# A change to a kernel

A Trainium2 kernel in raw Bass. Each change is traced through the code before it is run; then its result is given, and at the end why.

## The inputs

From the reference program:

~~~python
D_MODEL = 1024
BATCH = 1
SEQ = 512
DEPTH = 1
GRID_W = 64
CTX_LEN = 256
N_MIXERS = 2
N_A_LAYERS = (DEPTH + N_MIXERS - 1) // N_MIXERS
N_B_LAYERS = DEPTH // N_MIXERS
POOL_WINDOWS = (2, 4, 8, 16)
POOL_GROUPS = 4
POOL_GROUP_DIM = D_MODEL // POOL_GROUPS
NA_HEADS = 16
NA_HEAD_DIM = D_MODEL // NA_HEADS
WIN_H = 8
WIN_W = 16
COL_BAND = 2 * WIN_W
D_FF = 2816
CONV_W = 3
ADA_CHUNKS = 6
EPS = 1e-6
NEG_INF = -1e30
DEPTH_2 = 2
CHUNK = 64
Q_BLOCK = 128
N_HEADS = 16
HEAD_DIM = 64
D_ATT = N_HEADS * HEAD_DIM
SSM_GROUP = 16
D_SSM = D_MODEL
N_GROUPS = D_SSM // SSM_GROUP
STATE = 64
_FF_RAW = -(-8 * D_MODEL // 3)
D_FF_2 = -(-_FF_RAW // 256) * 256
N_FOX = (DEPTH_2 + 1) // 2
N_S5 = DEPTH_2 // 2
DT_MIN = 1e-3
DT_MAX = 1e-1
_drawn_inputs = setup_inputs
def setup_inputs(seed=0):
    out = dict(first_inputs(seed))
    for name, value in second_inputs(seed + 1).items():
        if name != "x":
            out[name + "_2"] = value
    return out
def setup_inputs(seed=0):
    import zlib
    import numpy as np
    out = dict(_drawn_inputs(seed))
    spreads = {}
    factors = {'ffn_conv_b': 3.846,
     'fox_q_gain_2': 4.061,
     'fox_k_gain_2': 4.102,
     's5_lam_re_2': 200.0,
     'mix_post_gain_2': 2.757,
     'ffn_post_gain_2': 3.717,
     's5_log_dt_2': 37.28,
     's5_lam_im_2': 34.456,
     's5_b_re_2': 48.048,
     's5_b_im_2': 48.224,
     's5_c_re_2': 48.864,
     's5_c_im_2': 48.12}
    for name, (base, spread) in spreads.items():
        noise = np.random.default_rng([zlib.crc32(name.encode()), seed]).standard_normal(out[name].shape)
        drawn = base * np.exp(spread * noise) if base else spread * noise
        out[name] = jnp.asarray(drawn.astype(out[name].dtype))
    for name, factor in factors.items():
        out[name] = (out[name] * factor).astype(out[name].dtype)
    return out
~~~

## The kernel

This version passes the check below. Parts that the changes do not touch are left out, as marked.

~~~python
from contextlib import ExitStack
import numpy as np
import concourse.bass as bass
from concourse import mybir
P = 128
F32 = mybir.dt.float32
F32R = mybir.dt.float32r
BF16 = mybir.dt.bfloat16
ALU = mybir.AluOpType
ACT = mybir.ActivationFunctionType
D = 1024
T = 512
TB = T // P
KT = D // P
# ... lines 15 to 24 left out
HEADS = 16
HD = D // HEADS
QB = T // P
NEG = -1e30
BLK = 8
NBLK = T // BLK
CH = 16
# ... lines 32 to 35 left out
HALF = T
# ... lines 37 to 46 left out
LEAD = 3
# ... lines 48 to 57 left out
S_QKG = S_V + KT
S_FO = S_QKG + 3 * KT
# ... lines 60 to 72 left out
        for first in (S_DN1, S_DN2, S_DN3):
# ... lines 74 to 82 left out
LAST = 5
# ... lines 84 to 86 left out
        self.eng, self.sem, self.n = eng, sem, 0
    def add(self, ins):
        ins.then_inc(self.sem, 1)
        self.n += 1
    def settle(self):
        self.eng.wait_ge(self.sem, self.n)
def build(nc, dram, out):
    with ExitStack() as ctx:
# ... lines 95 to 102 left out
        def sb(name, shape, dt=F32):
            return at(name, shape, dt, region(int(np.prod(shape)) * (2 if dt == BF16 else 4) // 4))
        def sem(name):
            return ctx.enter_context(nc.semaphore(name))
        xt = sb("xt", [TB, D])
        h_at = region(2 * KT * T)
        hh = at("hh", [KT, T], F32R, h_at)
        hl = at("hl", [KT, T], F32R, h_at + 4 * KT * T)
# ... lines 111 to 131 left out
        eps = sb("eps", [1])
        scrap = sb("scrap", [1])
        ident = sb("ident", [P])
        blk64 = sb("blk64", [P])
        ones_f = sb("ones_f", [P])
        ident_bf = sb("ident_bf", [P], BF16)
# ... lines 138 to 146 stand in the diff
        bias_a = sb("bias_a", [TB])
        std1 = sb("std1", [TB])
        std2 = sb("std2", [TB])
        rn1 = sb("rn1", [TB])
# ... lines 151 to 166 left out
        def in_hid(name, shape, dt, col):
            assert col + int(np.prod(shape)) <= HT * 2 * T, name
            return at(name, shape, dt, hid_at + 4 * col)
# ... lines 170 to 191 left out
        scale_bc = at("scale_bc", [D], F32, scr_at)
        band_f = in_h("band_f", [3, 4, BAND], F32, 0)
        rcnt = in_h("rcnt", [4, T + 2 * PAD], F32, KT * T)
        junk_x = in_h("junk_x", [D], F32, KT * T - D)
# ... lines 196 to 207 stand in the diff
        wf_hi = in_hid("wf_hi", [KT, P], F32R, FX + 2 * T)
# ... lines 209 to 221 stand in the diff
        KW = KPAD + P
        b_raw = in_h("b_raw", [2, PAIRS, CH], F32, 0)
        r_tab = in_h("r_tab", [2, 4, P], F32, 0)
        cc = in_h("cc", [2, PAIRS, CH], F32, D)
# ... lines 226 to 252 left out
        y_dram = nc.dram_tensor("y_scratch", (KT, P, T), F32, kind="Internal").ap()
        q_dram = nc.dram_tensor("q_scratch", (KT, P, 8, P), F32, kind="Internal").ap()
        bank = [ctx.enter_context(nc.psum_tensor(f"bank{i}", [P, T], F32)) for i in range(8)]
# ... lines 256 to 267 left out
        lo_done = sem("lo_done")
        slot_mm = sem("slot_mm")
# ... lines 270 to 314 left out
        dve_own = sem("dve_own")
# ... lines 316 to 339 left out
        z_ready = sem("z_ready")
        sel_done = sem("sel_done")
        sqh_done = sem("sqh_done")
        qf_done = sem("qf_done")
        hs_mm = sem("hs_mm")
        ln_done = sem("ln_done")
        hr_done = sem("hr_done")
# ... lines 347 to 352 stand in the diff
        pt_mm = sem("pt_mm")
        pth_done = sem("pth_done")
        pt_done = sem("pt_done")
        pv_mm = sem("pv_mm")
        o_done = sem("o_done")
# ... lines 358 to 383 left out
            return bank[BANK_B[q] + b]
        def vcols(name):
            return slice(VCOL[name], VCOL[name] + KT)
        def rows(g):
# ... lines 388 to 400 stand in the diff
        def h_view(h, q, b, half):
            tiles = h[:, 4 * half:4 * half + 4, :]
            if q == 3:
                return tiles.rearrange("p k (s j) -> p k s j", s=BLK)[:, :, :, CH * b:CH * b + CH]
            return tiles[:, :, P * b:P * b + P]
        def t_view(src, q):
            if q == 3:
                return src.rearrange("p (k j s) -> p k s j", k=4, s=BLK)
            return src.rearrange("p (k t) -> p k t", k=4)
# ... lines 410 to 418 left out
        def y_read(eng, i):
# ... lines 420 to 422 left out
            src = y_dram[i].rearrange("(s c) (g j) -> g c s j", c=CH, g=8)
# ... lines 424 to 427 left out
        def _(sp):
            def ring_free(n):
                if n >= RING:
                    sp.wait_ge(slot_mm, n - RING + 1)
            def load_fm(n, src):
                ring_free(n)
                sp.dma_start(raw[:, n % RING, :], src).then_inc(raw_full[n % RING], 16)
# ... lines 435 to 637 left out
        def _(act):
            own = Tally(act, act_own)
            def hi(n):
                if n >= SLOTS:
                    return
                act.wait_ge(raw_full[n % RING], RAW_LANDED[n])
                if n < S_UP1:
                    act.wait_ge(pool_ws, n + 1)
                act.activation(w_hi[:, n % RING, :], raw[:, n % RING, :], ACT.Copy).then_inc(hi_done, 1)
# ... lines 647 to 653 left out
            def squares_a(q, n_last):
                act.wait_ge(slot_mm, n_last + 1)
                for b in range(TB):
                    if b >= 2:
                        act.wait_ge(sqa_done, TB * q + b - 1)
                    act.activation(junk[:, b % 2, :], bank_a(q, b)[:, :], ACT.Square,
                                   scale=1 / 32, accum_out=ss_a[:, b:b + 1]).then_inc(sqa_done, 1)
            def evict_h(q, b):
                for h in range(2):
                    act.wait_ge(t_mm, 8 * q + 2 * b + h + 1)
                    src = bank_a(q, 2 * (b % 2) + h)[:, :]
                    act.activation(h_view(hh, q, b, h), t_view(src, q), ACT.Copy).then_inc(hh_done, 1)
            def boundary(q, first):
                for b in range(TB):
# ... lines 668 to 672 left out
                    act.activation(junk[:, b % 2, :], bank_b(q, b)[:, :], ACT.Square,
                                   scale=1 / 32, accum_out=ss_b[:, b:b + 1]).then_inc(sqb_done, 1)
# ... lines 675 to 691 left out
                    own.add(act.activation(junk_h[:, :], xt[:, b, :], ACT.Square, scale=1 / 32,
                                           accum_out=ss_x[:, b:b + 1]))
# ... lines 694 to 701 left out
            def out_half(q, b):
                act.wait_ge(t_mm, 8 * q + 2 * b + 1)
                src = bank_a(q, 2 * (b % 2))[:, :]
                act.activation(of[:, 0:4, P * b:P * b + P], src.rearrange("p (k t) -> p k t", k=4), ACT.Copy)\
                   .then_inc(of_act, 1)
            def conv_up(first, f, base):
                for j in range(HT):
# ... lines 709 to 713 left out
                    for s in range(2):
# ... lines 715 to 717 left out
                        act.activation(scr[:, 2 * s, :], bank[base + (2 * j + s) % 4][:, :], ACT.Identity,
                                       scale=convw[:, j, 4 * s + 1:4 * s + 2],
                                       bias=convw[:, j, 4 * s + 3:4 * s + 4]).then_inc(conv_mid, 1)
                    act.wait_ge(tap_done, 2 * j + 1)
                    act.activation(scr[:, 1, :], scr[:, 0, :], ACT.Gelu_apprx_tanh).then_inc(act_done, 1)
            def silu_up(first, f, base):
                for j in range(HT):
                    n = first + 2 * j
                    hi(n + LEAD)
                    act.wait_ge(slot_mm, n + 1)
# ... lines 728 to 731 left out
            def store_tables(i, b0):
# ... lines 733 to 737 left out
                for t in range(2):
                    act.activation(w1_new[:, t, :, :].rearrange(flat), bank[b0 + t][:, :], ACT.Copy).then_inc(w1_done, 1)
# ... lines 740 to 744 left out
            def down(q, first, t0=None):
                for idx in range(DNS):
# ... lines 747 to 751 left out
                    act.wait_ge(slot_mm, first + idx + 1)
# ... lines 753 to 760 left out
            def s5_small_functions(part):
                if part == 1:
                    act.wait_ge(s5_small, 16 * 12)
                    act.activation(s5s[:, 3, :], s5s[:, 2, :], ACT.Exp).then_inc(s5_act, 1)
                if part == 2:
                    act.wait_ge(s5_par, 1)
                    act.activation(s5s[:, 6, :], s5s[:, 4, :], ACT.Exp).then_inc(s5_act, 1)
# ... lines 768 to 771 left out
            def startup():
# ... lines 773 to 782 left out
                act.activation(vec_t[0:ADA_B, :], bank[0][0:ADA_B, 0:P], ACT.Copy).then_inc(vec_done, 1)
                act.wait_ge(xt_done, 2 * TB)
                for b in range(TB):
                    own.add(act.activation(junk_x[:, :], xt[:, b, :], ACT.Square, scale=1 / 32,
                                           accum_out=ss_x[:, b:b + 1]))
                    own.settle()
                act.activation(std2[:, :], ss_x[:, :], ACT.Sqrt, bias=eps[:, 0:1]).then_inc(std_x, 1)
                act.wait_ge(r_x, 1)
                act.wait_ge(xf_mm, 2 * TB)
                for b in range(TB):
                    act.activation(u[:, b, :], xt[:, b, :], ACT.Copy, scale=rn2[:, b:b + 1]).then_inc(xr_done, 1)
                act.wait_ge(band_done, 1)
                act.activation(band_hi[:, :, :, :], band_f[:, :, :, :], ACT.Copy).then_inc(bandh_done, 1)
                bc_copy(0, gpost, 2)
                bc_copy(1, gpre, 4)
                for n in range(2):
                    hi(S_POOL + n)
                act.wait_ge(bc_mm, 2)
                for b in range(TB):
                    act.wait_ge(u_done, b + 1)
                    act.activation(u_hi[:, b, :], u[:, b, :], ACT.Copy).then_inc(uh_done, 1)
                act.wait_ge(bandl_done, 1)
                for k in range(KT):
                    act.wait_ge(win_mm, k + 1)
                    act.activation(hh[:, k, :], bank[k][:, :], ACT.Copy).then_inc(vh_done, 1)
                bc_copy(2, gpost, 0)
                squares_a(0, S_POOL)
# ... lines 810 to 827 stand in the diff
                    src = (bank_b(1, b) if f == 0 else bank_a(1, b))[:, :].rearrange("p (j c) -> p j c", j=4)
                    act.activation(vo_hi[:, 4 * f + 1:4 * f + 5, P * b:P * b + P], src, ACT.Copy).then_inc(vv_hi, 1)
            def fox():
                for idx in range(KT):
                    hi(S_V + idx + LEAD)
                    if idx == 4:
                        act.wait_ge(wf_in, 16 * 8)
                        act.activation(wf_hi[:, :, :], wf_raw[:, :, :], ACT.Copy).then_inc(wf_split, 1)
# ... lines 836 to 839 left out
                act.wait_ge(z_ready, 1)
                lz = cums[0:CR, :]
                own.add(act.activation(lz, f_z[0:CR, :], ACT.Abs))
                own.settle()
                own.add(act.activation(lz, lz, ACT.Exp, scale=-1.0))
                own.settle()
                act.activation(lz, lz, ACT.Ln, bias=1.0).then_inc(f_act, 1)
# ... lines 847 to 886 stand in the diff
                squares_a(2, S_FO + 3)
                hi(S_UP2)
                boundary(2, S_UP2)
            def evict_u(i):
                act.wait_ge(slot_mm, S_S5I + i + 1)
                act.activation(us[:, i, :], bank[4 + i % 2][:, :], ACT.Copy).then_inc(ut_done, 1)
# ... lines 893 to 904 left out
            def high_y(i):
                act.wait_ge(y_in[i % 4], 16 * BLK * (i // 4 + 1))
                act.activation(hh[:, i, :], yfm[:, i, :], ACT.Copy).then_inc(yh_done, 1)
            def gate(m):
                act.wait_ge(slot_mm, S_GLU + m + 1)
# ... lines 910 to 969 left out
        def _(dve):
            own = Tally(dve, dve_own)
            def lo(n):
                if n >= SLOTS:
                    return
                dve.wait_ge(hi_done, n + 1)
                dve.tensor_tensor(w_lo[:, n % RING, :], raw[:, n % RING, :], w_hi[:, n % RING, :].bitcast(F32),
                                  ALU.subtract).then_inc(lo_done, 1)
# ... lines 978 to 993 left out
            def low_h(q, b):
                for h in range(2):
                    dve.wait_ge(hh_done, 8 * q + 2 * b + h + 1)
                    src = bank_a(q, 2 * (b % 2) + h)[:, :]
                    dve.tensor_tensor(h_view(hl, q, b, h), t_view(src, q), h_view(hh, q, b, h).bitcast(F32),
                                      ALU.subtract).then_inc(hl_done, 1)
            def out_half(q, b):
                dve.wait_ge(t_mm, 8 * q + 2 * b + 2)
                src = bank_a(q, 2 * (b % 2) + 1)[:, :]
                dve.tensor_copy(of[:, 4:8, P * b:P * b + P], src.rearrange("p (k t) -> p k t", k=4)).then_inc(of_dve, 1)
            def boundary(q, first):
                dve.wait_ge(ya_done, TB * (q + 1))
                for b in range(TB):
# ... lines 1007 to 1037 left out
                    for h in range(2):
                        cols = slice(HALF * h, HALF * h + HALF)
# ... lines 1040 to 1051 left out
            def two_dots(b):
                for t in range(2):
                    wt = ada[:, b, t * D:(t + 1) * D]
                    dot = dve.tensor_tensor_reduce(wt, wt, csil[:, :], 1.0, 0.0, ALU.mult, ALU.add,
                                                   accum_out=dots[:, 2 * b + t:2 * b + t + 1])
# ... lines 1057 to 1101 left out
            def silu_up(first, f, base):
                for j in range(HT):
# ... lines 1104 to 1106 left out
                    dve.wait_ge(slot_mm, n + 2)
# ... lines 1108 to 1128 left out
            def start_tables(t0):
                dve.wait_ge(slot_mm, S_DN1 if t0 == 0 else S_DN2)
# ... lines 1131 to 1171 left out
            def down(q, first, t0=None):
                if t0 is not None:
                    start_tables(t0)
                for idx in range(DNS):
                    lo(first + idx + LEAD)
                    if t0 is not None:
# ... lines 1178 to 1181 left out
                                tables(t0 + t)
                    if idx == DNS - TAIL:
                        break
                    if idx == HALF_DN - 1:
# ... lines 1186 to 1233 stand in the diff
                    cols = slice(P * b, P * b + P)
                    src = (bank_b(1, b) if f == 0 else bank_a(1, b))[:, :].rearrange("p (j c) -> p j c", j=4)
                    dve.tensor_tensor(vo_lo[:, 4 * f + 1:4 * f + 5, cols], src,
                                      vo_hi[:, 4 * f + 1:4 * f + 5, cols].bitcast(F32), ALU.subtract).then_inc(vv_done, 1)
            def forget():
                dve.wait_ge(f_mm, 1)
                z, lf, one, c = f_z[0:CR, :], f_lf[0:CR, :], f_one[0:CR, :], cums[0:CR, :]
                dve.tensor_scalar(z, bank[3][0:CR, :], bf_col[0:CR, 0:1], None, ALU.add).then_inc(z_ready, 1)
                own.add(dve.memset(one, 1.0))
                dve.wait_ge(z_ready, 1)
                ts(lf, z, 0.0, None, ALU.min)
                dve.wait_ge(f_act, 1)
                tt(lf, lf, c, ALU.subtract)
# ... lines 1247 to 1249 left out
                own.add(dve.tensor_copy(c_tab[0:CR, :], z))
# ... lines 1251 to 1255 left out
            def fox():
                own.add(dve.memset(bf_col[:, :], 0.0))
                dve.wait_ge(slot_mm, S_V)
                dve.memset(wf_raw[:, :, :], 0.0).then_inc(wf_zero, 1)
                own.add(dve.tensor_scalar(qk_gain[:, 0:1], vec[:, QK_GAIN:QK_GAIN + 1], HD ** -0.5, None, ALU.mult))
                own.add(dve.tensor_copy(qk_gain[:, 1:2], vec[:, QK_GAIN + 1:QK_GAIN + 2]))
                tt(selcol[0:CR, :], ident[0:CR, 0:HEADS], ident[0:CR, 2 * HEADS:3 * HEADS], ALU.add)
                for c in (HD, HD + 2 * HEADS):
                    tt(selcol[0:CR, :], selcol[0:CR, :], ident[0:CR, c:c + HEADS], ALU.add)
                dve.tensor_copy(sel[0:CR, :, :], selcol[0:CR, :].unsqueeze(2).to_broadcast([CR, HEADS, P]))\
                   .then_inc(sel_done, 1)
                for idx in range(KT):
                    lo(S_V + idx + LEAD)
                    if idx == 4:
                        dve.wait_ge(wf_split, 1)
                        dve.tensor_tensor(wf_lo[:, :, :], wf_raw[:, :, :], wf_hi[:, :, :].bitcast(F32), ALU.subtract)\
                           .then_inc(wf_split, 1)
                    if idx == 5:
                        values_low(0)
                values_low(1)
                forget()
                for i in range(-1, KT):
# ... lines 1278 to 1313 stand in the diff
                lo(S_UP2)
                boundary(2, S_UP2)
            def recurrence(i):
                p, x = i % 2, xs[:, i % 4, :, :, :].rearrange("p t r j -> p t (r j)")
# ... lines 1318 to 1329 left out
                own.add(dve.tensor_tensor(same[:, 1, :], same[:, 1, :], cross[:, 1, :], ALU.subtract))
                own.settle()
                for t in range(2):
                    for r in range(4):
                        cols = slice(NBLK * r, NBLK * r + NBLK)
# ... lines 1335 to 1346 left out
            def gate(m):
# ... lines 1348 to 1353 left out
                dve.tensor_tensor(z_lo[:, m, :], z, z_hi[:, m, :].bitcast(F32), ALU.subtract).then_inc(z_done, 1)
# ... lines 1355 to 1371 left out
            def startup():
# ... lines 1373 to 1385 left out
                dve.reciprocal(rn2[:, :], std2[:, :]).then_inc(r_x, 1)
# ... lines 1387 to 1450 left out
        def _(pool):
# ... lines 1452 to 1591 left out
        def _(pe):
            def passes(dst, w_h, w_l, r_h, r_l, first, last):
                pe.matmul(dst, w_h, r_h, start=first, stop=False, skip_group_check=True)
                pe.matmul(dst, w_h, r_l, start=False, stop=False, skip_group_check=True)
                return pe.matmul(dst, w_l, r_h, start=False, stop=last, skip_group_check=True)
            def fm_part(n, dst, rh, rl, k0, k1):
                s = n % RING
                for k in range(k0, k1):
                    mm = passes(dst, w_hi[:, s, P * k:P * k + P], w_lo[:, s, P * k:P * k + P], rh[:, k, :], rl[:, k, :],
                                k == 0, k == KT - 1)
                return mm
            def fm_slot(n, dst, rh, rl):
                pe.wait_ge(lo_done, n + 1)
                fm_part(n, dst, rh, rl, 0, KT).then_inc(slot_mm, 1)
# ... lines 1606 to 1611 left out
            def transpose_block(q, b):
                for h in range(2):
# ... lines 1614 to 1626 left out
                    for k in range(4):
                        cols = slice(P * (4 * h + k), P * (4 * h + k) + P)
                        src = xt[:, b, cols] if q == LAST else htok[:, b % 2, cols]
# ... lines 1630 to 1650 left out
            def half_fm(q, n, dst, half, k0, k1):
                s = n % RING
                def part(t):
# ... lines 1654 to 1744 left out
            def half_slot(n, idx, banks, before):
                pe.wait_ge(lo_done, n + 1)
# ... lines 1747 to 1751 left out
                mm.then_inc(slot_mm, 1)
            def startup():
# ... lines 1754 to 1764 left out
                pe.transpose(bank[0][0:ADA_B, 0:P], vec[:, 0:ADA_B], ident[:, :]).then_inc(vec_mm, 1)
# ... lines 1766 to 1770 left out
                for blk in range(TB):
# ... lines 1772 to 1775 left out
                    for k in range(KT):
                        cols = slice(P * k, P * k + P)
# ... lines 1778 to 1785 left out
                pe.wait_ge(lo_done, S_POOL + 1)
                for b in range(TB):
                    mm = pool_slot(0, b, bank_a(0, b)[:, :])
                mm.then_inc(slot_mm, 1)
                pe.wait_ge(lo_done, S_POOL + 2)
# ... lines 1791 to 1794 left out
                pe.sem_inc(slot_mm, 1)
# ... lines 1796 to 1800 left out
            def pool_slot(s, b, dst):
                cols = slice(P * b, P * b + P)
                for g in range(2):
                    for k in range(2):
                        w = slice(2 * P * (2 * g + k), 2 * P * (2 * g + k) + 2 * P)
                        mm = passes(dst[:, 2 * P * g:2 * P * g + 2 * P], hh[:, 4 * s + 2 * g + k, cols],
# ... lines 1807 to 1852 stand in the diff
                pe.wait_ge(vv_done, TB)
                for k in range(KT):
# ... lines 1855 to 1866 stand in the diff
                    kk = 2 * idx + k
                    for b in blocks:
                        mm = tm_part(n, k, b, bank_a(2, b)[:, :], vo_hi[:, kk, :], vo_lo[:, kk, :], kk == 0, kk == KT - 1)
                return mm
            def fox():
                def value_part(idx, k, blocks):
                    f, kk = idx // 4, 2 * (idx % 4) + k
                    for b in blocks:
                        dst = (bank_b(1, b) if f == 0 else bank_a(1, b))[:, :]
                        mm = tm_part(S_V + idx, k, b, dst, hh[:, kk, :], hl[:, kk, :], kk == 0, kk == KT - 1)
                    return mm
                pe.wait_ge(lo_done, S_V + 1)
# ... lines 1879 to 1882 left out
                pe.wait_ge(lo_done, S_V + 2)
# ... lines 1884 to 1887 left out
                for idx in range(2):
                    value_part(idx, 0, (2, 3))
                    value_part(idx, 1, (2, 3)).then_inc(slot_mm, 1)
                for idx in range(2, KT):
                    pe.wait_ge(lo_done, S_V + idx + 1)
                    value_part(idx, 0, range(TB))
                    value_part(idx, 1, range(TB)).then_inc(slot_mm, 1)
                forget_logits()
                for i in range(-1, KT):
                    n = S_QKG + 3 * (i + 1)
                    nxt = i + 1 if i + 1 < KT else None
                    if i == 0:
# ... lines 1900 to 1952 stand in the diff
                p = i % 2
                pe.wait_ge(ub_in[i % 2], 16 * (i // 2 + 1))
                pe.wait_ge(w1_in[p], 16 * (i // 2 + 1))
# ... lines 1956 to 1988 left out
            def glu_part(ms, k0, k1):
                pe.wait_ge(y_done, k1)
                for m in ms:
                    if k0 == 0:
                        pe.wait_ge(lo_done, S_GLU + m + 1)
# ... lines 1994 to 2000 left out
                    if k1 == KT:
                        mm.then_inc(slot_mm, 1)
            def s5():
# ... lines 2004 to 2032 left out
                for idx in range(4):
                    n = S_S5O + idx
                    pe.wait_ge(lo_done, n + 1)
# ... lines 2036 to 2124 left out
~~~

## The check

Each version is built for the chip and then run in the instruction-level simulator with its race detector on. The run must end, and the outputs must be finite and agree with the reference within bounds. A version can fail by a data race, a semaphore race, a deadlock, NaN or inf, wrong values, a read of memory that it has not written, or a refusal by the build. The simulator fills memory that was never written with NaN and refuses most reads of bytes that still belong to an earlier tile.

## Change 1, to the kernel above

~~~diff
--- before.py
+++ after.py
@@ -138,9 +138,9 @@
         causal = sb("causal", [P], BF16)
         qk_gain = sb("qk_gain", [2])
         bf_col = sb("bf_col", [1])
-        nmax = sb("nmax", [QB])
-        rsum = sb("rsum", [QB])
-        rinv = sb("rinv", [QB])
+        nmax = sb("nmax", [2 * QB])
+        rsum = sb("rsum", [2 * QB])
+        rinv = sb("rinv", [2 * QB])
         ss_a = sb("ss_a", [TB])
         ss_b = sb("ss_b", [TB])
         ss_x = sb("ss_x", [TB])
@@ -196,12 +196,17 @@
         band_hi = at("band_hi", [3, 4, BAND], F32R, whi_at + 4 * 2 * SW)
         band_lo = at("band_lo", [3, 4, BAND], F32R, raw_at + 4 * 2 * SW)
         NP_ = P * QB * (QB + 1) // 2
-        prob = in_hid("prob", [NP_], F32, 0)
-        pt_hi = in_hid("pt_hi", [NP_], F32R, NP_)
-        pt_lo = in_hid("pt_lo", [NP_], F32R, 2 * NP_)
-        vo_hi = in_hid("vo_hi", [KT + 1, T], F32R, 4 * D)
-        vo_lo = in_hid("vo_lo", [KT + 1, T], F32R, 4 * D + 9 * T)
-        FX = 4 * D + 18 * T
+        prob = in_hid("prob", [2, NP_], F32, 0)
+        pt_hi = in_hid("pt_hi", [2, NP_], F32R, 2 * NP_)
+        pt_lo = in_hid("pt_lo", [2, NP_], F32R, 4 * NP_)
+        f_z = in_hid("f_z", [T], F32, 0)
+        f_lf = in_hid("f_lf", [T], F32, T)
+        f_one = in_hid("f_one", [T], F32, 2 * T)
+        cums = in_hid("cums", [T], F32, 3 * T)
+        VX = 6 * NP_
+        vo_hi = in_hid("vo_hi", [KT + 1, T], F32R, VX)
+        vo_lo = in_hid("vo_lo", [KT + 1, T], F32R, VX + 9 * T)
+        FX = VX + 18 * T
         qk = in_hid("qk", [4, T], F32R, FX)
         qf = in_hid("qf", [2, T], F32, FX + 4 * T)
         wf_raw = in_hid("wf_raw", [KT, P], F32, FX)
@@ -209,13 +214,8 @@
         wf_lo = in_hid("wf_lo", [KT, P], F32R, FX + 4 * T)
         gsig = in_hid("gsig", [2, T], F32, FX + 6 * T)
         sq = in_hid("sq", [2, T], F32, FX + 8 * T)
-        hr = in_hid("hr", [2, T], F32, FX + 10 * T)
-        c_tab = in_hid("c_tab", [T], F32R, FX + 12 * T)
-        cums = in_hid("cums", [T], F32, FX + 13 * T)
-        f_z = in_hid("f_z", [T], F32, FX + 14 * T)
-        f_lf = in_hid("f_lf", [T], F32, FX + 15 * T)
-        f_one = in_hid("f_one", [T], F32, FX + 16 * T)
-        s_p = in_hid("s_p", [T], F32, FX + 17 * T)
+        hr = in_hid("hr", [2, T], F32, FX + 8 * T)
+        c_tab = in_hid("c_tab", [T], F32R, FX + 10 * T)
         sel = at("sel", [HEADS, P], F32R, scr_at)
         QW = NPW * CH
         KPAD = (BLK - 1) * CH
@@ -347,6 +347,7 @@
         qk_done = sem("qk_done")
         g_done = sem("g_done")
         s_mm = sem("s_mm")
+        s_bank = sem("s_bank")
         mx_done = sem("mx_done")
         exp_done = sem("exp_done")
         p_done = sem("p_done")
@@ -388,13 +389,25 @@
             return slice(STATE * (g % 2), STATE * (g % 2) + STATE)
         def by_half(g):
             return 4 * (g % 2) + g // 2
-        S_AT = [bank[2][:, 0:P], bank[3][:, 0:2 * P], bank[2][:, P:4 * P], bank[4][:, :]]
+        def s_at(h, qb):
+            return (bank[4 + h][:, 0:P], bank[6][:, 2 * P * h:2 * P * h + 2 * P], bank[4 + h][:, P:4 * P],
+                    bank[2 + h][:, :])[qb]
+        def t_at(h, kb):
+            return (bank[2 + h][:, :], bank[4 + h][:, 0:3 * P], bank[6][:, 2 * P * h:2 * P * h + 2 * P],
+                    bank[4 + h][:, 3 * P:4 * P])[kb]
+        def row_at(h, qb):
+            at_ = h if qb == 3 else 2 + 3 * h + qb
+            return slice(at_, at_ + 1)
+        WIDE, REST = [(0, 3), (1, 3)], [(0, 2), (1, 2), (0, 1), (1, 1), (0, 0), (1, 0)]
         P_AT = [0, P, 3 * P, 6 * P]
-        T_AT = [bank[5][:, :], bank[6][:, 0:3 * P], bank[3][:, 2 * P:4 * P], bank[6][:, 3 * P:4 * P]]
         PT_AT = [0, 4 * P, 8 * P, 7 * P]
-        T_PARTS = [(bank[3][:, 2 * P:4 * P], 8 * P, 2 * P), (bank[5][:, :], 0, 4 * P), (bank[6][:, :], 4 * P, 4 * P)]
-        PV_BANK = bank[7]
-        HS_BANK = [bank[5], bank[6]]
+        HS_BANK = [bank[7], bank[1]]
+        def pv_bank(jj, h):
+            return bank[7] if h == 0 else bank[1 if jj + 1 < KT else 5]
+        def t_parts(pt):
+            return [(bank[2][:, :], pt[:, 0, 0:4 * P]), (bank[3][:, :], pt[:, 1, 0:4 * P]),
+                    (bank[4][:, :], pt[:, 0, 4 * P:8 * P]), (bank[5][:, :], pt[:, 1, 4 * P:8 * P]),
+                    (bank[6][:, :].rearrange("p (h c) -> p h c", h=2), pt[:, :, 8 * P:10 * P])]
         CR = HD + 3 * HEADS
         def table_bank(q, t):
             return BANK_B[q] if t < 2 else 4 - BANK_B[q]
@@ -810,18 +823,24 @@
                 bc_copy(3, gpre, 4)
                 bc_copy(4, gsh, 6)
                 boundary(0, S_UP1)
-            def attend_exp(hd):
-                act.wait_ge(mx_done, hd + 1)
-                for qb in range(QB):
-                    w = P * (qb + 1)
-                    act.activation(prob[:, P_AT[qb]:P_AT[qb] + w], S_AT[qb], ACT.Exp,
-                                   bias=nmax[:, qb:qb + 1], accum_out=rsum[:, qb:qb + 1]).then_inc(exp_done, 1)
-            def attend_pt(hd):
-                act.wait_ge(pt_mm, hd + 1)
-                if hd:
-                    act.wait_ge(pv_mm, hd)
-                for b, c, w in T_PARTS:
-                    act.activation(pt_hi[:, c:c + w], b, ACT.Copy).then_inc(pth_done, 1)
+            def attend_exp(jj):
+                for part, heads in enumerate((WIDE, REST)):
+                    act.wait_ge(mx_done, 2 * jj + part + 1)
+                    for h, qb in heads:
+                        r = row_at(h, qb)
+                        act.activation(prob[:, h, P_AT[qb]:P_AT[qb] + P * (qb + 1)], s_at(h, qb), ACT.Exp,
+                                       bias=nmax[:, r], accum_out=rsum[:, r]).then_inc(exp_done, 1)
+            def attend_pt(jj):
+                if jj:
+                    act.wait_ge(pv_mm, jj)
+                for t, (src, dst) in enumerate(t_parts(pt_hi)):
+                    act.wait_ge(pt_mm, 5 * jj + t + 1)
+                    act.activation(dst, src, ACT.Copy).then_inc(pth_done, 1)
+            def head_scale(nxt, t):
+                act.wait_ge(hs_mm, 2 * nxt + t + 1)
+                act.activation(hr[:, t, :], HS_BANK[t][:, :], ACT.Ln, bias=eps[:, 0:1]).then_inc(ln_done, 1)
+                act.wait_ge(ln_done, 2 * nxt + t + 1)
+                act.activation(hr[:, t, :], hr[:, t, :], ACT.Exp, scale=-0.5).then_inc(hr_done, 1)
             def values_out(f, n):
                 act.wait_ge(slot_mm, n + 1)
                 for b in range(TB):
@@ -847,40 +866,29 @@
                 for i in range(-1, KT):
                     n = S_QKG + 3 * (i + 1)
                     nxt = i + 1 if i + 1 < KT else None
-                    if i >= 1:
-                        attend_pt(2 * i - 1)
                     if i >= 0:
-                        attend_exp(2 * i)
+                        attend_exp(i)
                     hi(n + LEAD)
                     if nxt is not None:
                         act.wait_ge(slot_mm, n + 1)
                         if nxt:
-                            act.wait_ge(hs_mm, 2 * nxt)
+                            act.wait_ge(qk_done, 2 * nxt)
                         act.activation(sq[:, 0, :], bank[0][:, :], ACT.Square).then_inc(sqh_done, 1)
-                    if i >= 0:
-                        attend_pt(2 * i)
+                    hi(n + 1 + LEAD)
                     if nxt is not None:
-                        hi(n + 1 + LEAD)
+                        head_scale(nxt, 0)
                         act.wait_ge(slot_mm, n + 2)
                         act.activation(sq[:, 1, :], bank[1][:, :], ACT.Square).then_inc(sqh_done, 1)
-                    else:
-                        hi(n + 1 + LEAD)
                     if i >= 0:
-                        attend_exp(2 * i + 1)
+                        attend_pt(i)
                     if nxt is not None:
+                        head_scale(nxt, 1)
                         hi(n + 2 + LEAD)
-                        for t in range(2):
-                            act.wait_ge(hs_mm, 2 * nxt + t + 1)
-                            act.activation(hr[:, t, :], HS_BANK[t][:, :], ACT.Ln, bias=eps[:, 0:1]).then_inc(ln_done, 1)
-                        for t in range(2):
-                            act.wait_ge(ln_done, 2 * nxt + t + 1)
-                            act.activation(hr[:, t, :], hr[:, t, :], ACT.Exp, scale=-0.5).then_inc(hr_done, 1)
                         act.wait_ge(slot_mm, n + 3)
                         if nxt >= 2:
-                            act.wait_ge(o_done, 2 * (nxt - 1))
+                            act.wait_ge(o_done, nxt - 1)
                         act.activation(gsig[:, nxt % 2, :], bank[0][:, :], ACT.Sigmoid).then_inc(g_done, 1)
                         act.preload_act_table_set("natural_log_exp_and_others")
-                attend_pt(2 * KT - 1)
                 prime(ACT.Sqrt)
                 for idx in range(5, KT):
                     hi(S_FO + idx)
@@ -1186,48 +1194,51 @@
                         early_half(q)
                 lo(first + DNS)
                 boundary(q, first + DNS)
-            def head_out(jj, head):
-                r = slice(HD * head, HD * head + HD)
-                dve.wait_ge(pv_mm, 2 * jj + head + 1)
+            def head_out(jj):
+                dve.wait_ge(pv_mm, jj + 1)
                 dve.wait_ge(g_done, jj + 1)
-                own.add(dve.tensor_tensor(s_p[r, :], PV_BANK[r, :], gsig[r, jj % 2, :], ALU.mult))
-                own.settle()
-                own.add(dve.tensor_copy(vo_hi[r, jj, :], s_p[r, :]))
-                own.settle()
-                dve.tensor_tensor(vo_lo[r, jj, :], s_p[r, :], vo_hi[r, jj, :].bitcast(F32), ALU.subtract)\
-                   .then_inc(o_done, 1)
-            def row_max(hd):
-                dve.wait_ge(s_mm, hd + 1)
-                for qb in (3, 0, 2, 1):
-                    own.add(dve.tensor_reduce(rinv[:, qb:qb + 1], S_AT[qb], mybir.AxisListType.X, ALU.max))
-                own.settle()
-                dve.tensor_scalar(nmax[:, :], rinv[:, :], -1.0, None, ALU.mult).then_inc(mx_done, 1)
-            def normalize(hd):
-                dve.wait_ge(exp_done, QB * (hd + 1))
-                own.add(dve.reciprocal(rinv[:, :], rsum[:, :]))
-                own.settle()
-                for qb in range(QB):
-                    pr = prob[:, P_AT[qb]:P_AT[qb] + P * (qb + 1)]
-                    dve.tensor_scalar(pr, pr, rinv[:, qb:qb + 1], None, ALU.mult).then_inc(p_done, 1)
-            def pt_split(hd):
-                for t, (b, c, w) in enumerate(T_PARTS):
-                    dve.wait_ge(pth_done, 3 * hd + t + 1)
-                    dve.tensor_tensor(pt_lo[:, c:c + w], b, pt_hi[:, c:c + w].bitcast(F32), ALU.subtract)\
-                       .then_inc(pt_done, 1)
+                z = gsig[:, jj % 2, :]
+                for h in range(2):
+                    r = slice(HD * h, HD * h + HD)
+                    own.add(dve.tensor_tensor(z[r, :], pv_bank(jj, h)[r, :], z[r, :], ALU.mult))
+                own.settle()
+                own.add(dve.tensor_copy(vo_hi[:, jj, :], z))
+                own.settle()
+                dve.tensor_tensor(vo_lo[:, jj, :], z, vo_hi[:, jj, :].bitcast(F32), ALU.subtract).then_inc(o_done, 1)
+            def row_max(jj):
+                for part, heads in enumerate((WIDE, REST)):
+                    dve.wait_ge(s_mm, 2 * jj + part + 1)
+                    for h, qb in heads:
+                        own.add(dve.tensor_reduce(rinv[:, row_at(h, qb)], s_at(h, qb), mybir.AxisListType.X, ALU.max))
+                    own.settle()
+                    r = slice(0, 2) if part == 0 else slice(2, 8)
+                    dve.tensor_scalar(nmax[:, r], rinv[:, r], -1.0, None, ALU.mult).then_inc(mx_done, 1)
+            def normalize(jj):
+                for part, heads in enumerate((WIDE, REST)):
+                    dve.wait_ge(exp_done, 2 * QB * jj + (2 if part == 0 else 2 * QB))
+                    r = slice(0, 2) if part == 0 else slice(2, 8)
+                    own.add(dve.reciprocal(rinv[:, r], rsum[:, r]))
+                    own.settle()
+                    for h, qb in heads:
+                        pr = prob[:, h, P_AT[qb]:P_AT[qb] + P * (qb + 1)]
+                        dve.tensor_scalar(pr, pr, rinv[:, row_at(h, qb)], None, ALU.mult).then_inc(p_done, 1)
+            def pt_split(jj):
+                for t, ((src, hi_), (_, lo_)) in enumerate(zip(t_parts(pt_hi), t_parts(pt_lo))):
+                    dve.wait_ge(pth_done, 5 * jj + t + 1)
+                    dve.tensor_tensor(lo_, src, hi_.bitcast(F32), ALU.subtract).then_inc(pt_done, 1)
             def copy_qk(nxt, t, n):
                 dve.wait_ge(sqh_done, 2 * nxt + t + 1)
                 dve.tensor_copy(qf[:, t, :], bank[t][:, :]).then_inc(qf_done, 1)
-            def make_qk(nxt):
-                for t in range(2):
-                    dve.wait_ge(qf_done, 2 * nxt + t + 1)
-                    dve.wait_ge(hr_done, 2 * nxt + t + 1)
-                    own.add(dve.scalar_tensor_tensor(qf[:, t, :], qf[:, t, :], qk_gain[:, t:t + 1], hr[:, t, :],
-                                                     ALU.mult, ALU.mult))
-                    own.settle()
-                    own.add(dve.tensor_copy(qk[:, 2 * t, :], qf[:, t, :]))
-                    own.settle()
-                    dve.tensor_tensor(qk[:, 2 * t + 1, :], qf[:, t, :], qk[:, 2 * t, :].bitcast(F32), ALU.subtract)\
-                       .then_inc(qk_done, 1)
+            def make_qk(nxt, t):
+                dve.wait_ge(qf_done, 2 * nxt + t + 1)
+                dve.wait_ge(hr_done, 2 * nxt + t + 1)
+                own.add(dve.scalar_tensor_tensor(qf[:, t, :], qf[:, t, :], qk_gain[:, t:t + 1], hr[:, t, :],
+                                                 ALU.mult, ALU.mult))
+                own.settle()
+                own.add(dve.tensor_copy(qk[:, 2 * t, :], qf[:, t, :]))
+                own.settle()
+                dve.tensor_tensor(qk[:, 2 * t + 1, :], qf[:, t, :], qk[:, 2 * t, :].bitcast(F32), ALU.subtract)\
+                   .then_inc(qk_done, 1)
             def values_low(f):
                 for b in range(TB):
                     dve.wait_ge(vv_hi, TB * f + b + 1)
@@ -1278,36 +1289,24 @@
                     n = S_QKG + 3 * (i + 1)
                     nxt = i + 1 if i + 1 < KT else None
                     if i >= 1:
-                        pt_split(2 * i - 1)
+                        head_out(i - 1)
                     if i >= 0:
-                        row_max(2 * i)
+                        row_max(i)
                     lo(n + LEAD)
                     if i >= 0:
-                        normalize(2 * i)
-                    if i >= 1:
-                        head_out(i - 1, 1)
+                        normalize(i)
                     if nxt is not None:
                         copy_qk(nxt, 0, n)
-                    if i >= 0:
-                        pt_split(2 * i)
                     lo(n + 1 + LEAD)
                     if nxt is not None:
+                        make_qk(nxt, 0)
                         copy_qk(nxt, 1, n + 1)
-                    if i == KT - 1:
-                        row_max(2 * i + 1)
-                        head_out(i, 0)
-                        normalize(2 * i + 1)
-                    elif i >= 0:
-                        head_out(i, 0)
-                        row_max(2 * i + 1)
+                    if i >= 0:
+                        pt_split(i)
+                    if nxt is not None:
                         lo(n + 2 + LEAD)
-                        normalize(2 * i + 1)
-                    else:
-                        lo(n + 2 + LEAD)
-                    if nxt is not None:
-                        make_qk(nxt)
-                pt_split(2 * KT - 1)
-                head_out(KT - 1, 1)
+                        make_qk(nxt, 1)
+                head_out(KT - 1)
                 for idx in range(5, KT):
                     lo(S_FO + idx)
                 early_half(2)
@@ -1807,46 +1806,50 @@
                                     hl[:, 4 * s + 2 * g + k, cols], w_hi[:, s, w], w_lo[:, s, w],
                                     g == 0 and k == 0, g == 1 and k == 1)
                 return mm
-            def scores(jj, head):
-                hd = 2 * jj + head
-                r = slice(HD * head, HD * head + HD)
-                cr = slice(HD * head, HD * head + 3 * HEADS)
+            def score_ops(jj, h, qb):
+                r, cr = slice(HD * h, HD * h + HD), slice(HD * h, HD * h + 3 * HEADS)
+                w, dst, qs = P * (qb + 1), s_at(h, qb), slice(P * qb, P * qb + P)
+                yield pe.matmul(dst, qk[r, 0, qs], qk[r, 2, 0:w], start=True, stop=False)
+                yield pe.matmul(dst, qk[r, 0, qs], qk[r, 3, 0:w], start=False, stop=False)
+                yield pe.matmul(dst, qk[r, 1, qs], qk[r, 2, 0:w], start=False, stop=False)
+                yield pe.matmul(dst, sel[cr, 2 * jj + h, :], c_tab[cr, 0:w], start=False, stop=False)
+                yield pe.matmul(dst[:, w - P:w], ident_bf[:, :], causal[:, :], start=False, stop=True)
+            def two_scores(jj, qb0, qb1):
+                for first, second in zip(score_ops(jj, 0, qb0), score_ops(jj, 1, qb1)):
+                    pass
+                return second
+            def scores(jj):
                 pe.wait_ge(qk_done, 2 * jj + 2)
-                if hd:
-                    pe.wait_ge(exp_done, QB * hd)
-                for qb in (3, 0, 2, 1):
-                    if qb == 1 and hd:
-                        pe.wait_ge(pt_done, 3 * (hd - 1) + 1)
-                    w = P * (qb + 1)
-                    dst, qs = S_AT[qb], slice(P * qb, P * qb + P)
-                    pe.matmul(dst, qk[r, 0, qs], qk[r, 2, 0:w], start=True, stop=False)
-                    pe.matmul(dst, qk[r, 0, qs], qk[r, 3, 0:w], start=False, stop=False)
-                    pe.matmul(dst, qk[r, 1, qs], qk[r, 2, 0:w], start=False, stop=False)
-                    pe.matmul(dst[:, w - P:w], ident_bf[:, :], causal[:, :], start=False, stop=False)
-                    mm = pe.matmul(dst, sel[cr, hd, :], c_tab[cr, 0:w], start=False, stop=True)
-                mm.then_inc(s_mm, 1)
-            def transposes(jj, head):
-                hd = 2 * jj + head
-                pe.wait_ge(p_done, QB * (hd + 1))
-                if hd:
-                    pe.wait_ge(pt_done, 3 * hd)
-                if head and jj + 1 < KT:
-                    pe.wait_ge(ln_done, 2 * (jj + 1) + 2)
-                for kb in range(QB):
+                if jj:
+                    pe.wait_ge(pt_done, 5 * jj)
+                two_scores(jj, 3, 3).then_inc(s_mm, 1)
+                two_scores(jj, 2, 1).then_inc(s_bank, 1)
+                two_scores(jj, 0, 2)
+                pe.wait_ge(s_bank, jj + 1)
+                two_scores(jj, 1, 0).then_inc(s_mm, 1)
+            def transposes(jj):
+                pe.wait_ge(p_done, 2 * QB * (jj + 1))
+                def block_row(h, kb):
                     for qb in range(kb, QB):
-                        mm = pe.transpose(T_AT[kb][:, P * (qb - kb):P * (qb - kb) + P],
-                                          prob[:, P_AT[qb] + P * kb:P_AT[qb] + P * kb + P], ident[:, :])
-                mm.then_inc(pt_mm, 1)
-            def values(jj, head):
-                hd = 2 * jj + head
-                pe.wait_ge(pt_done, 3 * (hd + 1))
-                if hd:
-                    pe.wait_ge(o_done, hd)
-                for kb in range(QB):
-                    c, w = PT_AT[kb], T - P * kb
-                    cols = slice(P * kb, P * kb + P)
-                    mm = passes(PV_BANK[:, P * kb:T], vo_hi[:, jj + 1, cols], vo_lo[:, jj + 1, cols],
-                                pt_hi[:, c:c + w], pt_lo[:, c:c + w], kb == 0, kb == QB - 1)
+                        at_ = P_AT[qb] + P * kb
+                        mm = pe.transpose(t_at(h, kb)[:, P * (qb - kb):P * (qb - kb) + P], prob[:, h, at_:at_ + P],
+                                          ident[:, :])
+                    return mm
+                block_row(0, 0).then_inc(pt_mm, 1)
+                block_row(1, 0).then_inc(pt_mm, 1)
+                for h in range(2):
+                    block_row(h, 1)
+                    block_row(h, 3).then_inc(pt_mm, 1)
+                block_row(0, 2)
+                block_row(1, 2).then_inc(pt_mm, 1)
+            def values(jj):
+                pe.wait_ge(pt_done, 5 * (jj + 1))
+                for h in range(2):
+                    for kb in range(QB):
+                        c, w = PT_AT[kb], T - P * kb
+                        cols = slice(P * kb, P * kb + P)
+                        mm = passes(pv_bank(jj, h)[:, P * kb:T], vo_hi[:, jj + 1, cols], vo_lo[:, jj + 1, cols],
+                                    pt_hi[:, h, c:c + w], pt_lo[:, h, c:c + w], kb == 0, kb == QB - 1)
                 mm.then_inc(pv_mm, 1)
             def forget_logits():
                 pe.wait_ge(wf_split, 2)
@@ -1855,12 +1858,9 @@
                     mm = passes(bank[3][:, :], wf_hi[:, k, :], wf_lo[:, k, :], hh[:, k, :], hl[:, k, :],
                                 k == 0, k == KT - 1)
                 mm.then_inc(f_mm, 1)
-            def head_sums(nxt):
-                if nxt == 0:
-                    pe.wait_ge(z_ready, 1)
-                for t in range(2):
-                    pe.wait_ge(sqh_done, 2 * nxt + t + 1)
-                    pe.matmul(HS_BANK[t][:, :], blk64[:, :], sq[:, t, :], start=True, stop=True).then_inc(hs_mm, 1)
+            def head_sum(nxt, t):
+                pe.wait_ge(sqh_done, 2 * nxt + t + 1)
+                pe.matmul(HS_BANK[t][:, :], blk64[:, :], sq[:, t, :], start=True, stop=True).then_inc(hs_mm, 1)
             def out_part(idx, blocks, last=False):
                 n = S_FO + idx
                 for k in range(2):
@@ -1900,53 +1900,46 @@
                         pe.wait_ge(sel_done, 3)
                         pe.wait_ge(ident_done, 2)
                     if i >= 0:
-                        scores(i, 0)
-                    if i >= 1:
-                        values(i - 1, 1)
+                        scores(i)
                     if nxt is None:
-                        pe.wait_ge(qf_done, 2 * KT)
-                        pe.wait_ge(g_done, KT)
-                        for idx in range(2):
-                            pe.wait_ge(lo_done, S_FO + idx + 1)
-                            pe.wait_ge(o_done, 4 * idx + 4)
-                            out_part(idx, (0, 1))
-                        transposes(i, 0)
-                        scores(i, 1)
-                        values(i, 0)
-                        pe.wait_ge(lo_done, S_FO + 3)
-                        pe.wait_ge(o_done, 12)
-                        out_part(2, (0, 1))
-                        transposes(i, 1)
-                        continue
+                        break
                     if nxt:
                         pe.wait_ge(g_done, nxt)
                     else:
                         pe.wait_ge(vv_done, 2 * TB)
+                        pe.wait_ge(z_ready, 1)
                     fm_slot(n, bank[0][:, :], hh, hl)
+                    pe.wait_ge(lo_done, n + 2)
+                    if nxt:
+                        pe.wait_ge(ln_done, 2 * nxt)
+                    if i >= 1:
+                        pe.wait_ge(o_done, i)
+                    fm_part(n + 1, bank[1][:, :], hh, hl, 0, 4)
+                    head_sum(nxt, 0)
+                    fm_part(n + 1, bank[1][:, :], hh, hl, 4, KT).then_inc(slot_mm, 1)
                     if i >= 0:
-                        transposes(i, 0)
-                    if nxt:
-                        pe.wait_ge(qf_done, 2 * nxt)
-                        pe.wait_ge(sqh_done, 2 * nxt)
-                    fm_slot(n + 1, bank[1][:, :], hh, hl)
-                    if i >= 0:
-                        values(i, 0)
-                        scores(i, 1)
-                    head_sums(nxt)
-                    pe.wait_ge(qf_done, 2 * nxt + 1)
+                        transposes(i)
+                    pe.wait_ge(qf_done, 2 * nxt + 2)
+                    head_sum(nxt, 1)
                     fm_slot(n + 2, bank[0][:, :], hh, hl)
                     if i >= 0:
-                        transposes(i, 1)
+                        pe.wait_ge(ln_done, 2 * nxt + 2)
+                        values(i)
                 fox_out()
             def fox_out():
-                pe.wait_ge(exp_done, 2 * KT * QB)
+                pe.wait_ge(qf_done, 2 * KT)
+                pe.wait_ge(g_done, KT)
+                pe.wait_ge(ln_done, 2 * KT)
                 for idx in range(3):
-                    out_part(idx, (2,))
-                values(KT - 1, 1)
+                    pe.wait_ge(lo_done, S_FO + idx + 1)
+                    pe.wait_ge(o_done, 2 * idx + 2)
+                    out_part(idx, (0, 1))
+                transposes(KT - 1)
+                values(KT - 1)
                 for idx in range(3):
-                    out_part(idx, (3,)).then_inc(slot_mm, 1)
+                    out_part(idx, (2, 3)).then_inc(slot_mm, 1)
                 pe.wait_ge(lo_done, S_FO + 4)
-                pe.wait_ge(o_done, 2 * KT)
+                pe.wait_ge(o_done, KT)
                 out_part(3, range(TB)).then_inc(slot_mm, 1)
                 tail(2, range(S_FO + 4, S_FO + KT), 0, KT, lambda k: vo_hi[:, k, :], lambda k: vo_lo[:, k, :])
             def states(i):
~~~

### Trace

1. Hunks in order.
   - nmax, rsum and rinv grow to 8 columns.
   - The `in_hid` layout moves. prob, pt_hi and pt_lo hold two heads, f_z/f_lf/f_one/cums sit under prob, hr lies on sq, and s_p goes.
   - Semaphore s_bank is new.
   - Bank maps: scores and transposes use banks 2 to 6, `HS_BANK = [bank[7], bank[1]]`, and pv_bank is 7 for head 0 and 1 (5 in the last trip) for head 1.
   - ACT: attend_exp and attend_pt run per pair, with a new head_scale and reordered loop.
   - DVE: head_out, row_max, normalize and pt_split run per pair, and make_qk runs per t.
   - PE: paired scores, transposes and values, a single head_sum, a reordered loop and a new fox_out.

2. Space. HT is 2816/128 = 22, so the limit is 22·2·512 = 22528 columns. NP_ = 1280, VX = 7680, FX = 7680 + 9216 = 16896, and c_tab ends at 16896 + 11·512 = 22528. It fits exactly. The three small tiles grow by 48 bytes per partition in all.

3. Does prob damage cums or f_z (columns 0 to 2047)? The first prob write follows `mx_done`, which follows row_max(0), `s_mm` and the PE wait `sel_done, 3`. DVE's forget precedes row_max and its own counts are settled there. The unprinted tail of forget is not judged. pt_hi starts at column 2560, clear of it.

4. hr over sq. `act.wait_ge(hs_mm, 2 * nxt + t + 1)` holds Ln until the matmul has read sq[t]. The next Square waits `qk_done, 2 * nxt`, so both make_qk reads of hr are over. Closed.

5. Score banks, jj = 0. The pairs are (qb3, qb3) in banks 2 and 3; (2,1) in banks 4 and 6; (0,2) in 4 and 5; (1,0) in 6 and 5. No pair shares a bank. Bank 6 gets head 1 (rows 64 on) and later head 0 (rows 0 on), different row tiles; the Trainium skill's PSUM page says such writes to one bank collide. `pe.wait_ge(s_bank, jj + 1)` stands between them. Each `start=True` falls after the bank's earlier group has ended, so cleared bits do no harm.

6. Counts. s_mm and mx_done rise 2 per pair, exp_done and p_done 8, pt_mm, pth_done and pt_done 5, pv_mm and o_done 1. normalize waits 8jj+2 and 8jj+8, matching two wide rows and six others. t_parts order is banks 2, 3, 4, 5, 6, and the five pt_mm increments finish those banks in that order. Columns agree: kb1 at 4P, kb3 at 7P, kb2 at 8P to 10P = 1280.

7. Reuse of banks 2 to 6. Transposes wait `p_done` 8(jj+1), after every exp read. Scores of the next pair wait `pt_done` 5jj, after every split read. Values wait `pt_done` 5(jj+1), and attend_pt waits `pv_mm, jj` before overwriting pt_hi. Closed.

8. Deadlock, middle trip i = 3, nxt = 4. PE scores need qk_done 8 and pt_done 15, both from trip 2. `o_done, i` = 3 comes from head_out(2), first on DVE, needing pv_mm 3 from trip 2. head_scale(4, 0) needs the head_sum placed inside the k projection, which needs only Square 0. Transposes precede the wait for qf_done 10, and copy_qk 1 precedes pt_split. ACT hi(n+4) is followed by DVE lo(n+4). In the last trip, hi(S_FO + 4) comes before attend_pt, needing a ring that need not first free S_FO. The old code likewise called it before attend_exp(15), which gated the first S_FO increment, so that constraint is unchanged. No cycle appears.

9. Banks 7 and 1 in a middle trip. values(i) writes them after ln_done 2nxt+2. In the next trip, `if i >= 1: pe.wait_ge(o_done, i)` precedes fm_part into bank 1 and head_sum into bank 7. o_done i is head_out(i-1), the reader of values(i-1). Closed for trips 1 to 6. gsig is also safe: Sigmoid for nxt waits o_done nxt-1.

10. Last trip, i = 7: PE runs scores(7), then `if nxt is None: break`, so the `o_done, i` wait of step 9 is skipped. What replaces it? fox_out waits qf_done 16, g_done 8, ln_done 16, then for idx 0 `lo_done, S_FO + 1` and `o_done, 2`, and writes blocks (0, 1) by out_part.

11. Which banks are those? The definition of bank_a and its base for q = 2 are left out. The old code wrote the same blocks after qf_done 16 and g_done 8, then used banks 5 and 6 for transposes before accumulating further into them. A base of 4 would therefore have ruined those sums, so blocks 0 and 1 are banks 0 and 1.

12. Who last used bank 1? values(6) with pv_bank(6, 1): 6+1 < 8 gives bank 1. Its reader is head_out(6), the first DVE work of trip 7: `own.add(dve.tensor_tensor(z[r, :], pv_bank(jj, h)[r, :], z[r, :], ALU.mult))` for h = 1, reported by o_done 7.

13. Does any PE wait before out_part(0) imply that read is over?
   - o_done 2 is head_out(1).
   - lo_done S_FO+1: slot S_FO is S_QKG+24, converted by lo(n+LEAD) in trip 6, where n = S_QKG+21. Trip 6, before head_out(6).
   - qf_done 16 and ln_done 16 are nxt = 7, also trip 6. g_done 8 is the Sigmoid of nxt = 7, which waited only o_done 6.
   - scores(7) waits qk_done 16 and pt_done 35, both DVE work of trip 6, and s_bank 8, PE's own.

   None reaches head_out(6). idx 1 and 2 wait o_done 4 and 6, still short of 7.

14. PE may therefore write bank 1 with `start` true while DVE reads it. The scores(7) matmuls probably give DVE time in practice, but nothing orders the two. The Trainium skill's PSUM page also says a TensorE write and a VectorE access to one bank and quadrant at once are a collision that hardware does not arbitrate.

15. Remaining places. Blocks (2, 3) in banks 2 and 3 come after values(7), hence after pt_done 40. Head 1 of pair 7 uses bank 5 after the same wait. idx 3 waits o_done 8. No further fault shows.

16. Weighing: layout, counts and waits hold for the middle trips. The missing order at the change to fox_out exists on every schedule as an unordered pair on bank 1, whatever the timing. The forecast is a data race reported between the first out_part matmul on bank 1 and the head_out(6) read.

Verdict before the run: it fails with a data race (chance of passing: 7 in 100).

### Result

The version failed with a data race.

~~~text
PsumBankConflict: PSUM bank conflict (core 0): PE WRITE(bank1) and the earlier DVE READ(bank1) both use PSUM bank 1, partitions 64-95, and nothing orders them: the earlier instruction is DVE instruction #856 and engine PE is only synchronized with DVE instructions through #854.
Prior Instruction I-4486 : DVE TensorTensor out=[dt.float32@gsig_142_set+65536:[[1024, 64], [1, 512]]] in=[dt.float32@bank1_set+32768:[[512, 64], [1, 512]], dt.float32@gsig_142_set+65536:[[1024, 64], [1, 512]]] op=AluOpType.mult  update:S[dve_own]++1
Current Instruction I-11102 :  PE Matmult out=[dt.float32@bank1_set:[[512, 128], [1, 512]]] in=[dt.float32r@w_hi_54_set:[[5120, 128], [256, 4], [1, 128]], dt.float32r@vo_hi_135_set+128:[[4608, 128], [1, 128]]] start_tensor_calc=True stop_tensor_calc=False tile_size=(128, 128) tile_position=(0, 0) 
~~~

## Why change 1 failed

Another version passed the same check. Against the failing version:

~~~diff
--- before.py
+++ after.py
@@ -1930,9 +1930,9 @@
                 pe.wait_ge(qf_done, 2 * KT)
                 pe.wait_ge(g_done, KT)
                 pe.wait_ge(ln_done, 2 * KT)
+                pe.wait_ge(o_done, KT - 1)
                 for idx in range(3):
                     pe.wait_ge(lo_done, S_FO + idx + 1)
-                    pe.wait_ge(o_done, 2 * idx + 2)
                     out_part(idx, (0, 1))
                 transposes(KT - 1)
                 values(KT - 1)
~~~

Change 1 moves head 1's value product for every pair but the last into bank 1: `return bank[7] if h == 0 else bank[1 if jj + 1 < KT else 5]`. `head_out(6)` reads it on DVE with `pv_bank(jj, h)[r, :]` times `z[r, :]`; the message shows that read on 64 rows and names partitions 64-95.

In earlier trips `pe.wait_ge(o_done, i)` stands before PE reuses bank 1. Trip 7 leaves at `if nxt is None: break`, so that wait is skipped. `fox_out` then starts `out_part(0, (0, 1))` after `o_done` 2 and other waits, all of which can be met before `head_out(6)`. Its `start=True` matmul writes bank 1 with nothing ordering it after the read. The message agrees: PE is synchronized with DVE through #854, and the read is #856.

The repair's `pe.wait_ge(o_done, KT - 1)`, 7, is met only when `head_out(6)` has incremented. That increment follows its `own.settle()` over both products, so the read is over: a cure. It also covers the removed waits of 2, 4 and 6.

The deciding rule is the checker's, stated in the message. The Trainium skill's PSUM page says a TensorE write and a VectorE read of one bank and quadrant at once collide and spoil data, so results on a chip could be wrong; the version was not run on one.

The trace in hindsight. The forecast was right. Steps 10 to 13 decided it: the skipped wait, the bank 1 use by `pv_bank(6, 1)`, and the waits that stop short of `head_out(6)`. Step 11 rested on inference, since `bank_a`'s base is left out; the message's `out=[dt.float32@bank1_set` settles it for bank 1.

Step 8's account of the last trip holds: the old code also called `hi(n + 1 + LEAD)` ahead of ACT work that the first `S_FO` increment needed, `attend_exp(2 * i + 1)` and then `attend_pt(2 * KT - 1)`, as it now stands ahead of `attend_pt(7)`. The deadlock doubt is settled by the passing version, which keeps this order.

To carry over. When a PSUM product is moved into a bank that a later phase also writes, follow the last trip through any early `break` and check that the reader's wait is still met before the next phase's first matmul into that bank.
